# A change to a kernel

A Trainium2 kernel in raw Bass. Each change is traced through the code before it is run; then its result is given, and at the end why.

## The inputs

From the reference program:

~~~python
D_MODEL = 1024
BATCH = 1
SEQ = 512
DEPTH = 1
HEAD_DIM = 64
A_HEADS = 8
A_Q_RANK = 256
A_V_LATENT = 128
IDX_HEADS = 8
IDX_DIM = 64
B_HEADS = 8
D_FF = 2816
MAX_TOPK = 256
Q_BLOCK = 128
ROPE_THETA = 10000.0
EPS = 1e-6
A_WIDTH = A_HEADS * HEAD_DIM
B_WIDTH = B_HEADS * HEAD_DIM
IN_SPLITS = (A_Q_RANK, HEAD_DIM, A_V_LATENT, IDX_DIM, IDX_HEADS,
             B_WIDTH, B_WIDTH, B_WIDTH, D_MODEL, D_MODEL)
IN_COLS = sum(IN_SPLITS)
CHUNK = 64
D_MIX = D_MODEL
M_HEADS = 4
M_WIDTH = D_MIX // 2
M_HEAD_DIM = M_WIDTH // M_HEADS
CONV_WIDTH = 4
A_HEADS_2 = 4
A_WIDTH_2 = D_MIX - M_WIDTH
A_HEAD_DIM = A_WIDTH_2 // A_HEADS_2
A_QK_DIM = A_HEAD_DIM // 2
IN_SIZES = (2 * M_WIDTH, M_WIDTH, M_WIDTH, M_HEADS, M_HEADS, A_WIDTH_2, A_WIDTH_2, A_WIDTH_2)
IN_COLS_2 = sum(IN_SIZES)
IN_SPLITS_2 = tuple(int(s) for s in np.cumsum(IN_SIZES)[:-1])
N_GROUPS = 4
EXPERTS_PER_GROUP = 8
N_EXPERTS = N_GROUPS * EXPERTS_PER_GROUP
TOP_K = 2
D_EXPERT = D_MODEL // 2
def setup_inputs(seed=0):
    out = dict(first_inputs(seed))
    for name, value in second_inputs(seed + 1).items():
        if name != "x":
            out[name + "_2"] = value
    return out
def setup_inputs(seed=0):
    import zlib
    import numpy as np
    out = dict(_drawn_inputs(seed))
    spreads = {}
    factors = {'g_cq': 3.033,
     'g_q_a': 5.344,
     'g_k_a': 6.546,
     'g_ffn2': 3.176,
     'norm1_w_2': 2.833,
     'b_igate_2': 64.0,
     'conv_b_2': 37.592,
     'm_norm_w_2': 40.44,
     'q_norm_w_2': 5.538,
     'k_norm_w_2': 5.764,
     'lambda_k1_2': 64.0,
     'a_norm_w_2': 33.112,
     'b_group_2': 29.056,
     'b_expert_2': 39.336,
     'norm2_w_2': 8.0}
    for name, (base, spread) in spreads.items():
        noise = np.random.default_rng([zlib.crc32(name.encode()), seed]).standard_normal(out[name].shape)
        drawn = base * np.exp(spread * noise) if base else spread * noise
        out[name] = __import__('jax').numpy.asarray(drawn.astype(out[name].dtype))
    for name, factor in factors.items():
        out[name] = (out[name] * factor).astype(out[name].dtype)
    return out
~~~

## The kernel

This version passes the check below. Parts that the changes do not touch are left out, as marked.

~~~python
import collections
import contextlib
import functools
import itertools
import numpy as np
import concourse.bass as bass
from concourse import mybir
F32 = mybir.dt.float32
F32R = mybir.dt.float32r
I32 = mybir.dt.int32
ALU = mybir.AluOpType
ACT = mybir.ActivationFunctionType
# ... lines 13 to 16 left out
CAP = 1024
NSTAGE, NSPLIT, AHEAD = 5, 4, 2
NB = 32
BLK = 64
NX = 15
# ... lines 22 to 24 left out
    at = 0
# ... lines 26 to 62 left out
class Step:
    def __init__(self, kind, **what):
        self.kind = kind
        self.key = self.unit = self.bank = self.y = self.gain = None
        self.n = self.m = self.k = self.i = 0
        for name in what:
            object.__setattr__(self, name, what[name])
class Use:
    def __init__(self, t, before, at):
        self.t, self.before, self.at = t, before, at
class Ring:
    def __init__(self, tiles):
        self.slots = collections.deque([t, None, n] for n, t in enumerate(tiles))
    def take(self, until):
        t, before, at = self.slots.popleft()
        self.slots.append([t, until, at])
        return Use(t, before, at)
# ... lines 80 to 82 left out
    def take(self, until, n=None):
        if n is None:
            n = self.turn = (self.turn + 1) % len(self.t)
        before, self.until[n] = self.until[n], until
        return Use(self.t[n], before, n)
class Unit:
    pass
# ... lines 90 to 93 left out
        self.sems, self.n, self.at, self.real, self.engine = {}, {}, {}, False, None
# ... lines 95 to 98 left out
    def did(self, stream, *key, by=1):
        name = stream if by == 16 else self.OWN.get(stream, self.engine)
        n = self.n[name] = self.n.get(name, 0) + by
        if not self.real:
            assert (stream,) + key not in self.at, (stream, key)
            self.at[(stream,) + key] = name, n
        assert self.at[(stream,) + key] == (name, n)
        return self.sem(name), by
    def after(self, stream, *key):
        if not self.real:
            return None, 1
        name, n = self.at[(stream,) + key]
        return self.sem(name), n
class Nothing:
    def then_inc(self, sem, by):
        return self
# ... lines 115 to 117 left out
    def wait_ge(self, sem, value):
        if self.e is not None and self.passed.get(id(sem), 0) < value:
            self.passed[id(sem)] = value
            self.e.wait_ge(sem, value)
# ... lines 122 to 125 left out
    def activation(self, *a, **k):
        return self.e.activation(*a, **k) if self.e is not None else Nothing()
    def preload_act_table_set(self, *a, **k):
        return self.e.preload_act_table_set(*a, **k) if self.e is not None else Nothing()
    def tensor_tensor(self, *a, **k):
        return self.e.tensor_tensor(*a, **k) if self.e is not None else Nothing()
    def tensor_scalar(self, *a, **k):
        return self.e.tensor_scalar(*a, **k) if self.e is not None else Nothing()
    def scalar_tensor_tensor(self, *a, **k):
        return self.e.scalar_tensor_tensor(*a, **k) if self.e is not None else Nothing()
# ... lines 136 to 143 left out
    def max(self, *a, **k):
        return self.e.max(*a, **k) if self.e is not None else Nothing()
# ... lines 146 to 157 left out
def build(nc, A, out):
    with contextlib.ExitStack() as ctx:
        counts = Counts(nc, ctx)
        did, after = counts.did, counts.after
        place = [(nc.sbuf_base + 63) // 64 * 64]
        names = [0]
        def sb(shape, dt=F32, name="t"):
            names[0] += 1
            size = int(np.prod(shape[1:])) * 4
            t = nc.alloc_sbuf_tensor_at(f"{name}_{names[0]}", shape, dt, offset=place[0])
            place[0] += (size + 63) // 64 * 64
            assert place[0] <= nc.sbuf_usable_end, (name, place[0], nc.sbuf_usable_end)
            return t
        def pair(shape, name="t"):
            return sb(shape, F32R, name + "H"), sb(shape, F32R, name + "L")
        def twice(size, name):
            at = place[0]
            t = sb([128, size], F32, name)
            return t, nc.alloc_sbuf_tensor_at(name + "L", [128, size], F32R, offset=at)
        def ring(n, shape, name):
            return Ring([sb(shape, F32, name) for _ in range(n)])
        banks = Banks([ctx.enter_context(nc.psum_tensor(f"bank{i}", [128, 512], F32)) for i in range(8)])
        x_place = place[0]
        xT = sb([128, 8, 512], F32, "xT")
# ... lines 182 to 189 left out
        rn, rcol = sb([128, 512], F32, "rn"), sb([128, 4, 4], F32, "rcol")
        mark0 = place[0]
        top_end = nc.sbuf_usable_end // 64 * 64 - 6144
        rstage = nc.alloc_sbuf_tensor_at("rstage", [128, len(RMATS) * 128], F32, offset=nc.sbuf_usable_end // 64 * 64 - 16384)
        moe_top = top_end - 4096 * NMOE
# ... lines 195 to 203 stand in the diff
        def col(name, k=0):
            at = COLS[name][0] + k
            return cols[:, at:at + 1]
        def mat(name):
            return mats[:, MATS.index(name), :]
        def wcols(name, c0, n, k0=0, K=8):
            v = A[name].rearrange("(k p) n -> p k n", p=128)
            return v[:, k0:k0 + K, c0:c0 + n]
        stages, highs = Ring(stage), Ring(wH)
        units = []
        ahead = [AHEAD]
        def unit(parts, k, n, until, whole=False):
# ... lines 216 to 228 left out
        def dense(steps, key, parts, K, act, until, ready=None, n=None):
            s = Step("dense", key=key, K=K, act=act, ready=ready)
            s.unit = unit([(0, parts)], K, 128, ("mm",) + key)
            s.bank = banks.take(until, n)
            steps.append(s)
            return s.bank
        def rows(steps, name, part, n, act, until, kk, b4=None):
            s = Step("rows", key=(name,), n=n, act=act, k=kk)
            s.unit = unit([(0, part(kk))], 2, n, ("mm", name, kk))
            s.banks = b4 or [banks.take((until, tt), tt) for tt in range(4)]
            steps.append(s)
# ... lines 240 to 246 stand in the diff
        def factor_columns(steps, gain, n=None):
            steps.append(Step("columns", gain=gain, bank=banks.take(("rcol", gain), n)))
        class Chunk:
# ... lines 250 to 257 left out
            def norm(self, steps, n=None):
# ... lines 259 to 264 left out
        def operand(steps, gain, k, ready):
            steps.append(Step("operand", gain=gain, k=k, ready=ready))
            steps.append(Step("square", gain=gain, k=k, ready=ready))
        def barrier(steps, *events):
            steps.append(Step("barrier", events=events))
# ... lines 270 to 316 stand in the diff
        W0 = [0, 128, 384, 768]
        REG = [(0, 0, 0), (1, 0, 512), (2, 0, 1024), (1, 384, 896)]
        PARTS = ((0, 0, 512), (1, 512, 512), (2, 1024, 256))
        def mixer1():
# ... lines 321 to 358 left out
            sg, mt = ring(4, [128, 512], "sg"), ring(2, [128, 512], "mt")
            M.mg = mg = pair([128, 8, 512], "mg")
            assert place[0] <= top_end - 4096
            high = itertools.cycle((4, 5, 6, 7))
            filled, left = [0], []
            def gate(n=None):
# ... lines 365 to 422 left out
            def b1(hd):
# ... lines 424 to 749 left out
            M.raw, cv = sb([128, 515], F32, "raw"), ring(2, [128, 512], "cv")
# ... lines 751 to 1046 left out
                        t = [nc.alloc_sbuf_tensor_at(f"stage_moe{n}{part}", [128, 1024], dt, offset=moe_top + 4096 * n) for part, dt in (("", F32), ("L", F32R))]
# ... lines 1048 to 1057 left out
        def moe():
# ... lines 1059 to 1166 left out
            def sums(a, b):
                for i in range(a, b):
                    M.yy.append(stages.take(("sum", i % 4, i // 4)))
                    add(Step("sum", n=i % 4, k=i // 4, t=M.yy[-1].t[0]))
# ... lines 1171 to 1225 left out
        def pe_program(pe):
            def mm3(o, a, b, start, stop, skip=False):
                pe.matmul(o, a[0], b[0], start=start, stop=False, skip_group_check=skip)
                pe.matmul(o, a[0], b[1], start=False, stop=False, skip_group_check=skip)
                return pe.matmul(o, a[1], b[0], start=False, stop=stop, skip_group_check=skip)
# ... lines 1231 to 1237 left out
            def free(use):
                if use.before:
                    pe.wait_ge(*after(*use.before))
            def dense(s):
                u, o = s.unit, s.bank.t
                pe.wait_ge(*after("w_lo", u.i))
                free(s.bank)
                if s.ready and s.ready not in ("norm", "ha"):
                    pe.wait_ge(*after(*s.ready))
                for k in range(s.K):
                    if s.ready == "norm":
                        pe.wait_ge(*after("h", s.gain, k))
                    if s.ready == "ha":
                        pe.wait_ge(*after("ha", k))
                    t = mm3(o[:, :], (u.H[:, k, :], u.L[:, k, :]), (s.act[0][:, k, :], s.act[1][:, k, :]), k == 0, k == s.K - 1)
                t.then_inc(*did("mm", *s.key))
            def dense_pair(s):
                for d, k0, k1 in ((0, 0, 7), (1, 0, 7), (0, 7, 8), (1, 7, 8)):
# ... lines 1256 to 1262 left out
                    if k1 == 8:
                        t.then_inc(*did("mm", *g.key))
            def down(s):
                free(s.bank)
                for k, (u, j) in enumerate(s.chunks):
# ... lines 1268 to 1274 stand in the diff
                pe.wait_ge(*after("mats_in",))
                free(s.bank)
                pe.matmul(s.bank.t[:, :], mat("ones"), acc[:, :], start=True, stop=True).then_inc(*did("nx", s.gain))
            def columns(s):
                pe.wait_ge(*after("nr", s.gain))
# ... lines 1280 to 1298 left out
            def chunk_turn(s):
                if s.rope:
# ... lines 1301 to 1309 stand in the diff
                    elif s.kind == "dense":
                        dense(s)
                    elif s.kind == "down":
                        down(s)
# ... lines 1314 to 1316 left out
            def mixer1_stage(steps, M):
                for s in steps:
# ... lines 1319 to 1376 left out
                    elif s.kind == "b1":
                        c, po = n // 2, slice(64 * (n % 2), 64 * (n % 2) + 64)
                        pe.wait_ge(*after("qk", c, 1))
                        for j in range(4):
                            bk, off, _ = REG[j]
# ... lines 1382 to 1387 left out
                    elif s.kind == "b2":
                        pe.wait_ge(*after("sp", n))
                        for j in range(4):
                            bk, off, _ = REG[j]
# ... lines 1392 to 1657 left out
        def act_program(act):
            state = {"table": None, "unit": 0}
            def table(name):
                if state["table"] != name:
                    state["table"] = name
                    act.preload_act_table_set(SETS[name])
            def free(use):
                if use.before:
                    act.wait_ge(*after(*use.before))
# ... lines 1667 to 1670 left out
            def weights_to(n):
                while state["unit"] <= min(n, M3.main - 1):
                    if not units[state["unit"]].whole:
                        round_weights(units[state["unit"]])
                    state["unit"] += 1
# ... lines 1676 to 1681 left out
            def norm(s):
# ... lines 1683 to 1720 left out
            def chunk_turn(s):
# ... lines 1722 to 1727 left out
                act.activation(s.out[0], s.y.t[:, :], ACT.Copy, scale=s.scale).then_inc(*did("chi", *s.key))
            def split_rows(s):
                name = s.key[0]
                act.wait_ge(*after("mm", name, 3))
# ... lines 1732 to 1741 stand in the diff
                        act.activation(rmats[:, :, :].rearrange("p a b -> p (a b)"), rstage[:, :], ACT.Copy)
# ... lines 1743 to 1749 stand in the diff
                        weights_for(s.unit)
                    elif s.kind == "gate_r":
                        act.wait_ge(*after("gate_r", *key))
                        table("silu")
                        act.activation(s.sg.t[:, :], s.sg.t[:, :], ACT.Silu).then_inc(*did("silu", *key))
                    elif s.kind == "gated":
                        act.wait_ge(*after("hf", *key))
                        act.activation(s.hid[0][:, s.m, :], s.hf.t[:, :], ACT.Copy).then_inc(*did("hidh", *key))
# ... lines 1758 to 2120 left out
        def dve_program(dve):
            state = {"unit": 0, "rt": 1}
            def free(use):
                if use.before:
                    dve.wait_ge(*after(*use.before))
# ... lines 2126 to 2128 left out
            def weights_to(n):
                while state["unit"] <= min(n, M3.main - 1):
                    if not units[state["unit"]].whole:
                        remainder(units[state["unit"]])
                    state["unit"] += 1
# ... lines 2134 to 2139 left out
            def low(L, src, H, scale=1.0):
                if scale == 1.0:
                    return dve.tensor_tensor(L, src, H.bitcast(F32), ALU.subtract)
                return dve.scalar_tensor_tensor(L, src, scale, H.bitcast(F32), ALU.mult, ALU.subtract)
            def columns(s):
# ... lines 2145 to 2171 left out
            def chunk_turn(s):
# ... lines 2173 to 2184 left out
                low(s.out[1], y[:, :], s.out[0], s.scale).then_inc(*did("c", *key))
            def split_rows(s):
                name = s.key[0]
                for tt in range(4):
                    dve.wait_ge(*after("hi_" + name, tt))
                    dve.scalar_tensor_tensor(s.out[1][:, tt, :], s.banks[tt].t[:, :], rcol[:, tt, 0:1], s.out[0][:, tt, :].bitcast(F32),
# ... lines 2191 to 2196 stand in the diff
                dve.tensor_scalar(ang[:, :], ang[:, :], col("inv_freq"), None, ALU.mult).then_inc(*did("ra", 1))
                dve.wait_ge(*after("ra", 1))
                magic = 12582912.0
                dve.tensor_scalar(nn[:, :], ang[:, :], float(1 / (2 * np.pi)), magic, ALU.mult, ALU.add).then_inc(*did("ra", 2))
                dve.wait_ge(*after("ra", 2))
                dve.tensor_scalar(nn[:, :], nn[:, :], magic, None, ALU.subtract).then_inc(*did("ra", 3))
# ... lines 2203 to 2205 left out
                for j, c in enumerate((c1, c2, c3)):
                    dve.wait_ge(*after("ra", 3 + j))
                    dve.scalar_tensor_tensor(ang[:, :], nn[:, :], -c, ang[:, :], ALU.mult, ALU.add).then_inc(*did("ra", 4 + j))
                dve.wait_ge(*after("ra", 6))
                dve.tensor_scalar(ang[:, :], ang[:, :], 3.1415925, -3.1415925, ALU.min, ALU.max).then_inc(*did("angle"))
                dve.wait_ge(*after("half_sin",))
                dve.tensor_tensor(cs[:, :], cs[:, :], cs[:, :], ALU.mult).then_inc(*did("ra", 7))
                dve.wait_ge(*after("ra", 7))
# ... lines 2214 to 2226 stand in the diff
                        weights_for(s.unit)
                    elif s.kind == "gate_r":
                        dve.wait_ge(*after("mm", "gate", *key))
                        dve.wait_ge(*after("nr", key[0]))
                        free(s.sg)
                        dve.tensor_tensor(s.sg.t[:, :], s.bank.t[:, :], rn[:, :], ALU.mult).then_inc(*did("gate_r", *key))
                    elif s.kind == "gated":
                        dve.wait_ge(*after("mm", "up", *key))
                        free(s.hf)
                        dve.tensor_tensor(s.hf.t[:, :], s.bu.t[:, :], rn[:, :], ALU.mult).then_inc(*did("up_r", *key))
                        dve.wait_ge(*after("silu", *key))
                        dve.wait_ge(*after("up_r", *key))
                        dve.tensor_tensor(s.hf.t[:, :], s.hf.t[:, :], s.sg.t[:, :], ALU.mult).then_inc(*did("hf", *key))
# ... lines 2240 to 2346 left out
                        dve.tensor_tensor(s.gt.t[:, :], s.bank.t[:, :], rn[:, :], ALU.mult).then_inc(*did("gt", n))
# ... lines 2348 to 2539 left out
                then(dve.tensor_tensor(R["lg"][:, :, :], s.bank.t[:, 0:144].rearrange("p (a n) -> p a n", a=4), wide(rcol[:, :, 0], [128, 4, 36]), ALU.mult), "lg")
                dve.wait_ge(*after("br",))
                then(dve.tensor_tensor(R["lg"][:, :, :], R["lg"][:, :, :], wide(R["br"][:, :], [128, 4, 36], 1), ALU.add))
# ... lines 2543 to 2607 left out
                then(dve.tensor_copy(M.pair[:, :], tf), "pair")
# ... lines 2609 to 2660 left out
                            dve.tensor_tensor(xt[:, tt, 512 * c:512 * c + 512], s.banks[i].t[:, :], xt[:, tt, 512 * c:512 * c + 512], ALU.add).then_inc(*did("add", n, i))
# ... lines 2662 to 2664 left out
            def moe_stage(steps, M):
                for s in steps:
# ... lines 2667 to 2675 left out
                    elif s.kind == "table":
                        shares(M)
                        indices(s, M)
                        last = R["B"][:, :, NB - 2:NB + NX]
# ... lines 2680 to 2688 left out
                        dve.tensor_copy(M.up[BLK:2 * BLK, 1:2], M.ws[0:BLK, 1:2]).then_inc(*did("up"))
# ... lines 2690 to 2710 left out
            for k in range(8):
                square(Step("square", gain="g_ffn1", k=k))
            ffn_stage(ffn1)
            mixer1_stage(mix1, M1)
            ffn_stage(ffn2)
# ... lines 2716 to 2725 stand in the diff
                        n += 1
                    if s.kind == "rope_tables":
                        pool.dma_start(posi[:, :], A["positions"].partition_broadcast(128).rearrange("p a n -> p (a n)")).then_inc(*did("pos_in", by=16))
                    elif s.kind == "barrier":
                        for e in s.events:
                            pool.wait_ge(*after(*e))
            def mixer1_stage(steps, M):
# ... lines 2733 to 2739 stand in the diff
                        pool.dma_start(gate_d[n], s.gt.t[:, :]).then_inc(*did("gst%d" % (n % 2), n, by=16))
                    elif s.kind == "load_gate":
                        pool.wait_ge(*after("gst%d" % (n % 2), n))
                        pool.wait_ge(*after("mm", "logits", 30))
                        if s.sg.before:
                            pool.wait_ge(*after(*s.sg.before))
                        pool.dma_start(s.sg.t[:, :], gate_d[n]).then_inc(*did("sg%d" % s.sg.at, n, by=16))
# ... lines 2747 to 2803 left out
        def sp_program(sp):
            def load(u, reg=None):
                if u.raw.before:
                    sp.wait_ge(*after(*u.raw.before))
                for n, (at, src) in enumerate(u.parts):
                    src = src(reg) if callable(src) else src
                    a, b = src.shape[-2], src.shape[-1]
                    last = n == len(u.parts) - 1
# ... lines 2812 to 2856 left out
        for program, done in ((sp_program, "sync_done"), (pe_program, "matmul_done"), (act_program, "scalar_done"),
                              (dve_program, "vector_done"), (pool_program, "gpsimd_done")):
# ... lines 2859 to 2881 left out
    def twice(v):
        return np.concatenate([v.reshape(-1), v.reshape(-1)])[:, None]
# ... lines 2884 to 2924 left out
~~~

## The check

Each version is built for the chip and then run in the instruction-level simulator with its race detector on. The run must end, and the outputs must be finite and agree with the reference within bounds. A version can fail by a data race, a semaphore race, a deadlock, NaN or inf, wrong values, a read of memory that it has not written, or a refusal by the build. The simulator fills memory that was never written with NaN and refuses most reads of bytes that still belong to an earlier tile. The race detector takes semaphore waits and drains, with what follows from them, as order. Queue order serves between TensorE's matmuls and transposes, except in the row-tile case below; on another engine it does not order a compute instruction's write after an earlier compute instruction's read, whatever the distance. It also counts as data races, when nothing orders them, two engines on one PSUM bank and 32-partition quadrant, reads included; two matmuls from different row tiles of one tiling mode into one bank and quadrant; and two Pool instructions in which different Q7 cores both read or both write the same 16 partitions, the cores being counted from each operand's start partition. A wait on an engine's compute instruction covers its earlier compute instructions. Most reads of SBUF or PSUM bytes last written under another tensor's name are refused, padding included.

## Change 1, to the kernel above

~~~diff
--- before.py
+++ after.py
@@ -195,9 +195,9 @@
         acc = nc.alloc_sbuf_tensor_at("acc", [128, 512], F32, offset=top_end)
         xsq = [nc.alloc_sbuf_tensor_at(f"xsq{k}", [128, 512], F32, offset=top_end + 2048 + 2048 * k) for k in range(2)]
         cs, sn = [nc.alloc_sbuf_tensor_at(n, [128, 512], F32, offset=top_end - 4096 + 2048 * k) for k, n in enumerate(("cs", "sn"))]
-        ang, nn = [nc.alloc_sbuf_tensor_at(n, [128, 512], F32, offset=top_end - 18432 + 2048 * k) for k, n in enumerate(("ang", "nn"))]
-        posi = nc.alloc_sbuf_tensor_at("posi", [128, 512], I32, offset=top_end - 14336)
-        zero = nc.alloc_sbuf_tensor_at("zero", [128, 1024], F32, offset=top_end - 22528)
+        ang, nn = [nc.alloc_sbuf_tensor_at(n, [128, 512], F32, offset=top_end - 14336 + 2048 * k) for k, n in enumerate(("ang", "nn"))]
+        posi = nc.alloc_sbuf_tensor_at("posi", [128, 512], I32, offset=top_end - 6144)
+        zero = nc.alloc_sbuf_tensor_at("zero", [128, 1024], F32, offset=top_end - 14336)
         h_rows = nc.dram_tensor("token_rows", (512, 1024), F32).ap()
         y_pairs = nc.dram_tensor("pair_results", (1024, 1024), F32).ap()
         gate_d = nc.dram_tensor("gates", (16, 128, 512), F32).ap()
@@ -240,7 +240,7 @@
             return s.banks
         def rings(ny=3, nsq=2):
             return ring(nsq, [128, 512], "sq"), ring(2, [128, 512], "rr"), ring(ny, [128, 512], "y")
-        RN_USED = {"g_ffn1": None, "g_mix": ("up_r", "g_ffn1", 1, 10), "g_ffn2": ("gt", 15), "norm1": ("up_r", "g_ffn2", 1, 10),
+        RN_USED = {"g_ffn1": None, "g_mix": ("up_r", "g_ffn1", 0, 3), "g_ffn2": ("gt", 15), "norm1": ("up_r", "g_ffn2", 0, 3),
                    "norm2": ("cy", "aqk", 3, 1)}
         def factor_row(steps, gain):
             steps.append(Step("norm", gain=gain, bank=banks.take(("nln", gain))))
@@ -270,47 +270,128 @@
         def ffn(gate, up, down, gain, nxt):
             place[0] = mark0
             steps = []
-            hid = pair([128, 11, 512], "hid")
-            sg, hf = ring(2, [128, 512], "sg"), ring(3, [128, 512], "hf")
-            for half in range(2):
-                for m in range(11):
-                    c0, key = (half * 11 + m) * 128, (gain, half, m)
-                    first = half == m == 0
-                    s = Step("gated", key=key, hid=hid, m=m)
-                    s.sg, s.hf = sg.take(("hf",) + key), hf.take(("hid",) + key)
-                    s.bg = dense(steps, ("gate",) + key, wcols(gate, c0, 128), 8, h, ("gate_r",) + key, "norm" if first else None)
-                    if first:
-                        steps[-1].gain = gain
-                    else:
-                        steps.append(Step("gate_r", key=key, sg=s.sg, bank=s.bg))
-                    s.bu = dense(steps, ("up",) + key, wcols(up, c0, 128), 8, h, ("up_r",) + key)
-                    if first:
-                        factor_row(steps, gain)
-                        steps.append(Step("gate_r", key=key, sg=s.sg, bank=s.bg))
-                    steps.append(s)
-                    if gain == "g_ffn1" and half == 0 and m == 2:
+            hid_at = place[0]
+            hid = pair([128, 8, 512], "hid")
+            hn = [nc.alloc_sbuf_tensor_at(f"hn{gain}{j}", [128, 4, 512], F32, offset=hid_at + 16384 * j + 8192) for j in range(2)]
+            sg, hf = ring(2, [128, 512], "sg"), ring(2, [128, 512], "hf")
+            begun = ("hf", gain, 0, 0)
+            stages.slots.append([twice(CAP, "stage_ffn"), begun, NSTAGE])
+            highs.slots.append([sb([128, CAP], F32R, "wH_ffn"), begun, NSPLIT])
+            half_h = Ring([sb([128, 512], F32R, "gH") for _ in range(2)])
+            s23, s14 = Ring([twice(1024, "s23")]), Ring([twice(1024, "s14") for _ in range(2)])
+            tmp = Ring([sb([128, 2, 256], F32, "tmp") for _ in range(2)])
+            ops = {}
+            for name in ("T1", "T2", "T3"):
+                raw, low = twice(1024, name)
+                high = sb([128, 1024], F32R, name + "H")
+                ops[name] = [x[:, :].rearrange("p (k n) -> p k n", k=4) for x in (high, low, raw)]
+            for name, top, c in (("B11", 0, 0), ("T4", 0, 256), ("B21", 1, 0), ("B22", 1, 256)):
+                ops[name] = [h[j][:, 4 * top:4 * top + 4, c:c + 256] for j in range(2)] + [hn[top][:, :, c:c + 256]]
+            assert place[0] <= top_end - 14336
+            def new_set(i, k, m):
+                w = Unit()
+                w.key = key = (gain, i, k)
+                c0 = m * 128
+                w.g = unit([(0, wcols(gate, c0, 128))], 8, 128, ("wp",) + key + (4,), whole=True)
+                w.u = unit([(0, wcols(up, c0, 128))], 8, 128, ("wp",) + key + (2,), whole=True)
+                w.s23, w.s14 = s23.take(("wp",) + key + (7,)), s14.take(("wp",) + key + (3,))
+                w.h23, w.h14 = highs.take(("wp",) + key + (7,)), highs.take(("wp",) + key + (3,))
+                w.hu, w.hg = highs.take(("wp",) + key + (2,)), half_h.take(("wp",) + key + (4,))
+                return w
+            def wino(w, k, last):
+                s = Step("wino", key=w.key, w=w, m=k, hid=hid, ops=ops, next=None, prev=last, upto=None)
+                s.b6, s.b7 = banks.take(("c6",) + w.key), banks.take(("g0",) + w.key)
+                s.b5, s.b1 = banks.take(("up1",) + w.key), banks.take(("hf",) + w.key)
+                s.sg, s.hf = sg.take(("hf",) + w.key), hf.take(("hid",) + w.key)
+                s.tmp = tmp.take(("up1",) + w.key)
+                steps.append(s)
+                return s
+            def plain(m):
+                c0, key = m * 128, (gain, 0, m)
+                first = m == 0
+                s = Step("gated", key=key, hid=hid, m=m)
+                s.sg, s.hf = sg.take(("hf",) + key), hf.take(("hid",) + key)
+                s.bg = dense(steps, ("gate",) + key, wcols(gate, c0, 128), 8, h, ("gate_r",) + key, "norm" if first else None)
+                if first:
+                    steps[-1].gain = gain
+                u = unit([(0, wcols(up, c0, 128))], 8, 128, ("mm", "up") + key)
+                w = new_set(0, 4, 4) if m == 3 else None
+                if m == 1:
+                    for k in range(4):
+                        steps.append(Step("hn", gain=gain, k=k, hn=hn))
+                elif m == 2:
+                    steps.append(Step("tsum", gain=gain, ops=ops, hn=hn, name="T1"))
+                    steps.append(Step("tsum", gain=gain, ops=ops, hn=hn, name="T3"))
+                elif m == 3:
+                    steps.append(Step("prep", w=w))
+                if not first:
+                    steps.append(Step("gate_r", key=key, sg=s.sg, bank=s.bg))
+                d = Step("dense", key=("up",) + key, K=8, act=h, ready=None, unit=u, bank=banks.take(("up_r",) + key))
+                s.bu = d.bank
+                steps.append(d)
+                if first:
+                    factor_row(steps, gain)
+                    steps.append(Step("gate_r", key=key, sg=s.sg, bank=s.bg))
+                if m == 1:
+                    for k in range(4, 8):
+                        steps.append(Step("hn", gain=gain, k=k, hn=hn))
+                elif m == 2:
+                    steps.append(Step("tsum", gain=gain, ops=ops, hn=hn, name="T2"))
+                    steps.append(Step("tsum", gain=gain, ops=ops, hn=hn, name="T4"))
+                steps.append(s)
+                if m == 2:
+                    if gain == "g_ffn1":
                         steps.append(Step("operands"))
-                    if gain == "g_ffn1" and half == 1 and m == 2:
-                        steps.append(Step("rope_tables"))
+                    for name in ("T2", "T3", "T1"):
+                        steps.append(Step("tsplit", gain=gain, ops=ops, name=name))
+                return w
+            m0 = 0
+            w = None
+            for i, K in enumerate((8, 7, 7)):
+                last = None
+                for k in range(K):
+                    if i == 0 and k < 4:
+                        w = plain(k)
+                        continue
+                    if i == 0 and k == 4:
+                        for name in ("B11", "T4", "B22", "B21"):
+                            steps.append(Step("tsplit", gain=gain, ops=ops, name=name))
+                    last = wino(w, k, last)
+                    if k < K - 1:
+                        last.next = w = new_set(i, k + 1, m0 + k + 1)
                 chunks = []
+                downs = []
                 for m in range(8):
-                    key = (gain, half, m)
-                    s = Step("down", key=key, gain=gain, i=half, m=m, hid=hid)
-                    while len(chunks) < 11 * m + 11:
-                        c, n = len(chunks), min(8, 88 - len(chunks))
+                    key = (gain, i, m)
+                    s = Step("down", key=key, gain=gain, i=i, m=m, hid=hid, K=K)
+                    while len(chunks) < K * m + K:
+                        c, n = len(chunks), min(8, 8 * K - len(chunks))
                         parts = []
-                        for m2 in range(c // 11, (c + n - 1) // 11 + 1):
-                            k0, k1 = max(0, c - 11 * m2), min(11, c + n - 11 * m2)
-                            parts.append(((11 * m2 + k0 - c) * 128, wcols(down, m2 * 128, 128, half * 11 + k0, k1 - k0)))
-                        u = unit(parts, n, 128, ("mm", "down", gain, half, (c + n - 1) // 11))
+                        for m2 in range(c // K, (c + n - 1) // K + 1):
+                            k0, k1 = max(0, c - K * m2), min(K, c + n - K * m2)
+                            parts.append(((K * m2 + k0 - c) * 128, wcols(down, m2 * 128, 128, m0 + k0, k1 - k0)))
+                        u = unit(parts, n, 128, ("mm", "down", gain, i, (c + n - 1) // K))
+                        if not chunks:
+                            last.upto = u.i + 1
+                            steps.append(Step("wino_end", last=last))
                         chunks += [(u, j) for j in range(n)]
-                    s.chunks = chunks[11 * m:11 * m + 11]
+                    s.chunks = chunks[K * m:K * m + K]
                     s.bank = b = banks.take(("x",) + key)
                     steps.append(s)
                     steps.append(Step("add_x", key=key, bank=b, m=m, by=0.5, ready=("mm", "down") + key))
-                    if half == 1:
+                    if i == 2:
                         operand(steps, nxt, m, ("x",) + key)
-                    steps.append(Step("ahead", unit=s.chunks[10][0]))
+                    steps.append(Step("ahead", unit=s.chunks[-1][0]))
+                    if gain == "g_ffn1" and i == 1 and m == 1:
+                        steps.append(Step("rope_tables"))
+                    if i < 2 and m == 6:
+                        downs.append(len(steps))
+                m0 += K
+                if i < 2:
+                    w = new_set(i + 1, 0, m0)
+                    steps.insert(downs[0], Step("prep", w=w))
+            for r, n in ((stages, NSTAGE), (highs, NSPLIT)):
+                r.slots = collections.deque(x for x in r.slots if x[2] != n)
             if gain == "g_ffn1":
                 barrier(steps, ("zeros", 7))
             return steps
@@ -1268,7 +1349,7 @@
                     pe.wait_ge(*after("w_lo", u.i))
                     if s.m == 0:
                         pe.wait_ge(*after("hid", s.gain, s.i, k))
-                    t = mm3(s.bank.t[:, :], (u.H[:, j, :], u.L[:, j, :]), (s.hid[0][:, k, :], s.hid[1][:, k, :]), k == 0, k == 10)
+                    t = mm3(s.bank.t[:, :], (u.H[:, j, :], u.L[:, j, :]), (s.hid[0][:, k, :], s.hid[1][:, k, :]), k == 0, k == s.K - 1)
                 t.then_inc(*did("mm", "down", *s.key))
             def norm(s):
                 pe.wait_ge(*after("acc", s.gain, 7))
@@ -1301,9 +1382,44 @@
                     pe.wait_ge(*(after("cg", *s.key) if s.gain is not None else after("cy", *s.key)))
                     free(s.bank3)
                     pe.matmul(s.bank3.t[:, :], mat("perm"), s.y.t[:, :], start=True, stop=True).then_inc(*did("cperm", *s.key))
+            def seventh(s, n, high, low, b, bank, more=False):
+                for k in range(4):
+                    at = slice(128 * k, 128 * k + 128)
+                    t = mm3(bank.t[:, 0:256], (high[:, at], low[:, at]), (b[0][:, k, :], b[1][:, k, :]), k == 0 and not more, k == 3, skip=True)
+                t.then_inc(*did("wp", *s.key, n))
+            def wino(s):
+                w, key, gain, o = s.w, s.key, s.key[0], s.ops
+                pe.wait_ge(*after("l23", *key))
+                pe.wait_ge(*after("tl", gain, "T2"))
+                free(s.b6)
+                seventh(s, 6, w.h23.t[:, 0:512], w.s23.t[1][:, 0:512], o["T2"], s.b6)
+                pe.wait_ge(*after("tl", gain, "T3"))
+                free(s.b7)
+                seventh(s, 7, w.h23.t[:, 512:1024], w.s23.t[1][:, 512:1024], o["T3"], s.b7)
+                pe.wait_ge(*after("l14", *key))
+                pe.wait_ge(*after("tl", gain, "T1"))
+                free(s.b5)
+                seventh(s, 5, w.h14.t[:, 0:512], w.s14.t[1][:, 0:512], o["T1"], s.b5)
+                pe.wait_ge(*after("lu", *key))
+                pe.wait_ge(*after("tl", gain, "B11"))
+                free(s.b1)
+                seventh(s, 1, w.hu.t[:, 0:512], w.u.raw.t[1][:, 0:512], o["B11"], s.b1)
+                pe.wait_ge(*after("lg", *key))
+                pe.wait_ge(*after("tl", gain, "T4"))
+                pe.wait_ge(*after("w7", *key))
+                seventh(s, 4, w.hg.t[:, :], w.g.raw.t[1][:, 512:1024], o["T4"], s.b7, more=True)
+                pe.wait_ge(*after("tl", gain, "B22"))
+                pe.wait_ge(*after("w5", *key))
+                seventh(s, 3, w.h14.t[:, 512:1024], w.s14.t[1][:, 512:1024], o["B22"], s.b5, more=True)
+                pe.wait_ge(*after("tl", gain, "B21"))
+                pe.wait_ge(*after("g1", *key))
+                pe.wait_ge(*after("u2", *key))
+                seventh(s, 2, w.hu.t[:, 512:1024], w.u.raw.t[1][:, 512:1024], o["B21"], s.b1, more=True)
             def ffn_stage(steps):
                 for s in steps:
-                    if s.kind == "norm":
+                    if s.kind == "wino":
+                        wino(s)
+                    elif s.kind == "norm":
                         norm(s)
                     elif s.kind == "columns":
                         columns(s)
@@ -1732,10 +1848,68 @@
                 act.wait_ge(*after("rcol", s.gain))
                 for tt in range(4):
                     act.activation(s.out[0][:, tt, :], s.banks[tt].t[:, :], ACT.Copy, scale=rcol[:, tt, 0:1]).then_inc(*did("hi_" + name, tt))
+            def high_g(w):
+                act.wait_ge(*after("land%d" % w.g.raw.at, w.g.i))
+                free(w.hg)
+                act.activation(w.hg.t[:, :], w.g.raw.t[0][:, 512:1024], ACT.Copy).then_inc(*did("hg", *w.key))
+            def high_23(w):
+                act.wait_ge(*after("s3", *w.key))
+                act.wait_ge(*after("s2", *w.key))
+                free(w.h23)
+                act.activation(w.h23.t[:, :], w.s23.t[0][:, :], ACT.Copy).then_inc(*did("h23", *w.key))
+            def high_14(w):
+                act.wait_ge(*after("s1", *w.key))
+                act.wait_ge(*after("s4", *w.key))
+                free(w.h14)
+                act.activation(w.h14.t[:, :], w.s14.t[0][:, :], ACT.Copy).then_inc(*did("h14", *w.key))
+            def high_u(w):
+                act.wait_ge(*after("land%d" % w.u.raw.at, w.u.i))
+                free(w.hu)
+                act.activation(w.hu.t[:, :], w.u.raw.t[0][:, :], ACT.Copy).then_inc(*did("hu", *w.key))
+            def high_hid(s):
+                act.wait_ge(*after("hf", *s.key))
+                act.activation(s.hid[0][:, s.m, :], s.hf.t[:, :], ACT.Copy).then_inc(*did("hidh", *s.key))
+            def wino(s):
+                key, w = s.key, s.next
+                if s.prev:
+                    high_hid(s.prev)
+                if w:
+                    high_g(w)
+                act.wait_ge(*after("wp", *key, 6))
+                free(s.tmp)
+                act.activation(s.tmp.t[:, 0, :], s.b6.t[:, 0:256], ACT.Copy).then_inc(*did("c6", *key))
+                if w:
+                    high_23(w)
+                table("silu")
+                act.wait_ge(*after("g1", *key))
+                act.activation(s.sg.t[:, 256:512], s.sg.t[:, 256:512], ACT.Silu).then_inc(*did("silu1", *key))
+                if w:
+                    high_14(w)
+                    high_u(w)
+                else:
+                    weights_to(s.upto)
+                act.wait_ge(*after("g0", *key))
+                act.activation(s.sg.t[:, 0:256], s.sg.t[:, 0:256], ACT.Silu).then_inc(*did("silu0", *key))
             def ffn_stage(steps):
                 for s in steps:
                     key = s.key
-                    if s.kind == "norm":
+                    if s.kind == "wino":
+                        wino(s)
+                    elif s.kind == "wino_end":
+                        high_hid(s.last)
+                    elif s.kind == "prep":
+                        high_g(s.w)
+                        high_23(s.w)
+                        high_14(s.w)
+                        high_u(s.w)
+                    elif s.kind == "tsplit":
+                        if s.name in ("T1", "T2", "T3"):
+                            act.wait_ge(*after("ts", s.gain, s.name))
+                        else:
+                            act.wait_ge(*after("ts", s.gain, "T4"))
+                            act.wait_ge(*after("mm", "up", s.gain, 0, 3))
+                        act.activation(s.ops[s.name][0], s.ops[s.name][2], ACT.Copy).then_inc(*did("th", s.gain, s.name))
+                    elif s.kind == "norm":
                         norm(s)
                     elif s.kind == "operands":
                         act.wait_ge(*after("rstage",))
@@ -1743,7 +1917,7 @@
                         act.activation(rident[:, :], mat("ident"), ACT.Copy)
                         act.activation(rones[:, :], mat("ones"), ACT.Copy).then_inc(*did("operands"))
                     elif s.kind == "down":
-                        weights_to(s.chunks[10][0].i)
+                        weights_to(s.chunks[-1][0].i)
                     elif s.kind == "ahead":
                         weights_for(s.unit)
                     elif s.kind == "dense":
@@ -2191,6 +2365,7 @@
                                              ALU.mult, ALU.subtract).then_inc(*did(name, tt))
             def rope_tables():
                 dve.wait_ge(*after("pos_in",))
+                dve.wait_ge(*after("zeros", 7))
                 dve.wait_ge(*after("mats_in",))
                 dve.tensor_copy(ang[:, :], posi[:, :]).then_inc(*did("ra", 0))
                 dve.wait_ge(*after("ra", 0))
@@ -2214,13 +2389,121 @@
                 dve.tensor_scalar(cs[:, :], cs[:, :], -2.0, 1.0, ALU.mult, ALU.add).then_inc(*did("ra", 8))
                 dve.wait_ge(*after("sin",))
                 dve.tensor_scalar(sn[:, :], sn[:, :], col("sgn"), None, ALU.mult).then_inc(*did("rope"))
+            def sum_2(w):
+                dve.wait_ge(*after("s1", *w.key))
+                dve.wait_ge(*after("land%d" % w.u.raw.at, w.u.i))
+                free(w.s23)
+                dve.tensor_tensor(w.s23.t[0][:, 0:512], w.s14.t[0][:, 0:512], w.u.raw.t[0][:, 0:512], ALU.subtract).then_inc(*did("s2", *w.key))
+            def sum_4(w):
+                dve.wait_ge(*after("s2", *w.key))
+                free(w.s14)
+                dve.tensor_tensor(w.s14.t[0][:, 512:1024], w.u.raw.t[0][:, 512:1024], w.s23.t[0][:, 0:512], ALU.subtract).then_inc(*did("s4", *w.key))
+            def low_23(w):
+                dve.wait_ge(*after("h23", *w.key))
+                dve.wait_ge(*after("s4", *w.key))
+                low(w.s23.t[1][:, :], w.s23.t[0][:, :], w.h23.t[:, :]).then_inc(*did("l23", *w.key))
+            def low_14(w):
+                dve.wait_ge(*after("h14", *w.key))
+                low(w.s14.t[1][:, :], w.s14.t[0][:, :], w.h14.t[:, :]).then_inc(*did("l14", *w.key))
+            def low_u(w):
+                dve.wait_ge(*after("hu", *w.key))
+                dve.wait_ge(*after("s3", *w.key))
+                low(w.u.raw.t[1][:, :], w.u.raw.t[0][:, :], w.hu.t[:, :]).then_inc(*did("lu", *w.key))
+            def low_g(w):
+                dve.wait_ge(*after("hg", *w.key))
+                dve.wait_ge(*after("s1", *w.key))
+                low(w.g.raw.t[1][:, 512:1024], w.g.raw.t[0][:, 512:1024], w.hg.t[:, :]).then_inc(*did("lg", *w.key))
+            def first_tokens(s):
+                dve.wait_ge(*after("wp", *s.key, 2))
+                dve.wait_ge(*after("silu0", *s.key))
+                dve.tensor_tensor(s.hf.t[:, 0:256], s.b1.t[:, 0:256], s.sg.t[:, 0:256], ALU.mult).then_inc(*did("hf", *s.key))
+            def low_hid(s):
+                dve.wait_ge(*after("hidh", *s.key))
+                low(s.hid[1][:, s.m, :], s.hf.t[:, :], s.hid[0][:, s.m, :]).then_inc(*did("hid", *s.key))
+            def wino(s):
+                key, w = s.key, s.next
+                c, d = s.tmp.t[:, 0, :], s.tmp.t[:, 1, :]
+                if s.prev:
+                    first_tokens(s.prev)
+                if w:
+                    low_g(w)
+                if s.prev:
+                    low_hid(s.prev)
+                dve.wait_ge(*after("c6", *key))
+                dve.wait_ge(*after("wp", *key, 7))
+                dve.tensor_tensor(d, s.b7.t[:, 0:256], c, ALU.add).then_inc(*did("w7", *key))
+                if w:
+                    sum_2(w)
+                    sum_4(w)
+                dve.wait_ge(*after("wp", *key, 5))
+                dve.wait_ge(*after("w7", *key))
+                dve.tensor_tensor(d, s.b5.t[:, 0:256], d, ALU.add).then_inc(*did("w5", *key))
+                if w:
+                    low_23(w)
+                dve.wait_ge(*after("wp", *key, 1))
+                dve.wait_ge(*after("w5", *key))
+                free(s.sg)
+                dve.tensor_tensor(s.sg.t[:, 256:512], s.b1.t[:, 0:256], d, ALU.add).then_inc(*did("g1", *key))
+                dve.tensor_tensor(c, s.b1.t[:, 0:256], c, ALU.add).then_inc(*did("u2", *key))
+                if w:
+                    low_14(w)
+                dve.wait_ge(*after("wp", *key, 4))
+                dve.wait_ge(*after("u2", *key))
+                dve.tensor_tensor(s.sg.t[:, 0:256], s.b7.t[:, 0:256], c, ALU.add).then_inc(*did("g0", *key))
+                if w:
+                    low_u(w)
+                else:
+                    weights_to(s.upto)
+                dve.wait_ge(*after("wp", *key, 3))
+                free(s.hf)
+                dve.tensor_tensor(s.hf.t[:, 256:512], s.b5.t[:, 0:256], c, ALU.add).then_inc(*did("up1", *key))
+                dve.wait_ge(*after("up1", *key))
+                dve.wait_ge(*after("silu1", *key))
+                dve.tensor_tensor(s.hf.t[:, 256:512], s.hf.t[:, 256:512], s.sg.t[:, 256:512], ALU.mult).then_inc(*did("second", *key))
+            def token_sum(s):
+                o, (top, bottom) = s.ops, s.hn
+                a, b = (slice(None), slice(None), slice(0, 256)), (slice(None), slice(None), slice(256, 512))
+                if s.name == "T1":
+                    dve.wait_ge(*after("hn", s.gain, 3))
+                    t = dve.tensor_tensor(o["T1"][2], top[b], top[a], ALU.subtract)
+                elif s.name == "T3":
+                    dve.wait_ge(*after("hn", s.gain, 7))
+                    t = dve.tensor_tensor(o["T3"][2], bottom[b], top[b], ALU.subtract)
+                elif s.name == "T2":
+                    dve.wait_ge(*after("ts", s.gain, "T1"))
+                    t = dve.tensor_tensor(o["T2"][2], bottom[b], o["T1"][2], ALU.subtract)
+                else:
+                    dve.wait_ge(*after("ts", s.gain, "T2"))
+                    t = dve.tensor_tensor(top[b], bottom[a], o["T2"][2], ALU.subtract)
+                t.then_inc(*did("ts", s.gain, s.name))
             def ffn_stage(steps):
                 for s in steps:
                     key = s.key
-                    if s.kind == "columns":
+                    if s.kind == "wino":
+                        wino(s)
+                    elif s.kind == "wino_end":
+                        first_tokens(s.last)
+                        low_hid(s.last)
+                    elif s.kind == "prep":
+                        sum_2(s.w)
+                        sum_4(s.w)
+                        low_g(s.w)
+                        low_23(s.w)
+                        low_14(s.w)
+                        low_u(s.w)
+                    elif s.kind == "hn":
+                        dve.wait_ge(*after("nr", s.gain))
+                        dve.scalar_tensor_tensor(s.hn[s.k // 4][:, s.k % 4, :], xT[:, s.k, :], col(s.gain, s.k), rn[:, :], ALU.mult, ALU.mult).then_inc(*did("hn", s.gain, s.k))
+                    elif s.kind == "tsum":
+                        token_sum(s)
+                    elif s.kind == "tsplit":
+                        o = s.ops[s.name]
+                        dve.wait_ge(*after("th", s.gain, s.name))
+                        low(o[1], o[2], o[0]).then_inc(*did("tl", s.gain, s.name))
+                    elif s.kind == "columns":
                         columns(s)
                     elif s.kind == "down":
-                        weights_to(s.chunks[10][0].i)
+                        weights_to(s.chunks[-1][0].i)
                     elif s.kind == "ahead":
                         weights_for(s.unit)
                     elif s.kind == "dense":
@@ -2716,10 +2999,25 @@
             mixer2_stage(mix2, M2)
             moe_stage(experts, M3)
         def pool_program(pool):
+            def sums(w):
+                g, u, gain = w.g.raw.t[0], w.u.raw.t[0], w.key[0]
+                pool.wait_ge(*after("hf", gain, 0, 0))
+                pool.wait_ge(*after("land%d" % w.g.raw.at, w.g.i))
+                if w.s14.before:
+                    pool.wait_ge(*after(*w.s14.before))
+                pool.tensor_tensor(w.s14.t[0][:, 0:512], g[:, 0:512], g[:, 512:1024], ALU.add).then_inc(*did("s1", *w.key))
+                pool.wait_ge(*after("land%d" % w.u.raw.at, w.u.i))
+                if w.s23.before:
+                    pool.wait_ge(*after(*w.s23.before))
+                pool.tensor_tensor(w.s23.t[0][:, 512:1024], u[:, 0:512], g[:, 0:512], ALU.subtract).then_inc(*did("s3", *w.key))
             def ffn_stage(steps):
                 n = 0
                 for s in steps:
-                    if s.kind == "gated" and s.key[0] == "g_ffn1" and n < 8:
+                    if s.kind in ("prep", "wino"):
+                        w = s.w if s.kind == "prep" else s.next
+                        if w:
+                            sums(w)
+                    if s.kind in ("gated", "wino") and s.key[0] == "g_ffn1" and n < 8:
                         pool.wait_ge(*after("zero",))
                         pool.wait_ge(*after("hid", *s.key))
                         pool.dma_start(y_pairs[128 * n:128 * n + 128, :], zero[:, :]).then_inc(*did("zeros", n, by=16))
@@ -2733,7 +3031,7 @@
                 for s in steps:
                     n = s.n
                     if s.kind == "load_wuv":
-                        pool.wait_ge(*after("mm", "down", "g_ffn1", 1, 7))
+                        pool.wait_ge(*after("mm", "down", "g_ffn1", 2, 7))
                         pool.dma_start(M.wuvF[:, :, :], A["w_uv_a"].rearrange("h c d -> c h d")).then_inc(*did("wuv_in", by=16))
                     elif s.kind == "gate":
                         pool.wait_ge(*after("gt", n))
~~~

### Trace

1. The hunks, in order.
 - Placement: `ang`, `nn`, `posi` and `zero` move; `zero` now shares bytes with `ang` and `nn`.
 - `RN_USED`: events become `up_r` of (0, 3).
 - `ffn`: `hid` shrinks to 8 rows and `hn` aliases its rows 4-7. The stage and high rings each gain a slot. Three parts of 8, 7 and 7 replace two of 11, and all but four column blocks use seven half-size products.
 - PE: `down` ends at `s.K - 1`; `seventh` and `wino` are new, with banks b6, b7, b5 and b1.
 - ACT: `high_*`, `wino`, `prep`, `tsplit`.
 - DVE: a wait on zeros 7, weight sums, low parts, `wino`, token sums.
 - Pool: `sums` (events s1, s3); zero stores now also follow `wino` steps.
 - Pool `load_wuv`: its wait becomes (2, 7).

2. Placement. `zero` covers top_end-14336 to -10240, exactly `ang` plus `nn`. Could `ang` overwrite a zero store's source? `dve.wait_ge(*after("zeros", 7))` precedes the first write to `ang`. Stores: 4 `gated` and 4 `wino` steps in part 0 give n = 0..7, so event 7 exists. `posi` sits at -6144..-4096 and `rstage` begins at -10240; `len(RMATS)` is not printed, so they may overlap. Pool's posi load comes after its wait on hid(0, 7), which follows ACT's later hidh, itself after the `rstage` copy on ACT. That covers the overlap.

3. `rn`. Are there readers later than up_r(0, 3)? `hn` reads it at m = 1 and gate_r(0, 3) comes earlier on DVE. The `wino` steps use tokens already scaled. The wait on up_r(0, 3) covers the earlier DVE instructions.

4. The algebra. Pool makes s1 = g0+g1 and s3 = u0-g0; DVE makes s2 = s1-u0 and s4 = u1-s2. Token sums: T1 = top b - top a, T3 = bottom b - top b, T2 = bottom b - T1, T4 = bottom a - T2. Then g1 = P1+P6+P7+P5, g0 = P7+P4+(P1+P6), up second = P5+P3+(P1+P6), up first = P1+P2. These are Winograd's identities, with the sign of T4 folded in. T4 overwrites `top[b]` after waiting on ts T2, which covers the T1 and T3 reads.

5. Shared banks. P4 is added into b7 after w7, P3 into b5 after w5, and P2 into b1 after g1 and u2. Each partial sum is read before PE returns to its bank, and each second group continues with start false. The Trainium skill's PSUM page says a matmul without `first_mm` accumulates where the bits are set; the first group set them over the same 256 columns. The sums hold.

6. `hn` under `hid`. hid row 4 high covers `hn[0]` row 0. Could ACT overwrite it before `tsplit` has read it? hidh(0, 4) waits hf, which waits wp 2, which PE issues after the tl events, and each tl waits its th. Both ACT's and DVE's reads are therefore complete. hid low over `hn[1]` follows hidh and the same chain.

7. Rings at the start. Plain units are 0..7, and the first whole units are 8 and 9, in the slots of units 2 and 3 (six stage slots). h23 of set 4 takes unit 3's high, h14 takes unit 4's, hu takes unit 5's. All those matmuls precede up3 on PE, so `prep` can finish before up3. The lines of `unit` are left out.

8. Pool against DVE, first wino trip (gain g_ffn1, k = 4). Pool's loop runs `sums(w)` with `w = s.next`, set 5. It then enters `if s.kind in ("gated", "wino") and s.key[0] == "g_ffn1" and n < 8`. The four gated steps left n = 4, so it executes `pool.wait_ge(*after("hid", *s.key))` for hid(g_ffn1, 0, 4). Is hid(0, 4) produced by DVE in the same trip? It is not: DVE's wino(4) ends at the `second` product and has no `low_hid` for itself. That comes one trip later, through `s.prev`.

9. DVE, trip k = 5, where prev is 4 and next is set 6, since `if k < K - 1: last.next = w = new_set(i, k + 1, ...)` with K = 8. The order is `first_tokens(s.prev)`, then `low_g(w)`, then `low_hid(s.prev)`. `low_g` holds `dve.wait_ge(*after("s1", *w.key))`, that is s1(g_ffn1, 0, 6). Only `low_hid`, issued behind that wait, makes hid(0, 4).

10. Who makes s1(0, 6)? Pool's `sums`, called with set 6 in Pool's step for wino(5). Pool reaches it only after the wait of step 8 on hid(0, 4). So Pool waits for hid(0, 4), DVE stands at s1(0, 6) before it, and s1(0, 6) lies behind Pool's wait. Could an earlier increment satisfy either wait? `did` records a running count per semaphore and `after` returns that exact count. Compute increments go by 1 on an engine's or `OWN` name and DMA increments on their own stream name. hid(0, 4) therefore needs the count that this very `low_hid` produces, and s1(0, 6) needs Pool's later sum. `wait_ge` skips a wait only when one at least as large has already been passed. The waits are real.

11. Does the plain part escape the same pattern? For gated(0, 3), hid is made in that step itself, and `prep` precedes it on Pool and DVE alike, so n = 3 completes. The cycle first closes at n = 4, on every schedule. In g_ffn2 the store branch is off, but the run does not get there.

12. The remaining places, briefly. `down` uses K chunks with `k == s.K - 1`, consistent with the `chunks` slices. The new Pool operands are SBUF fp32 tiles, and s1 and s3 write different tensors. `load_wuv` names the last down event of part 2, which exists. No second fault is apparent in them.

13. Weighing: step 10's cycle between Pool and DVE depends on neither timing nor data, and no printed line breaks it. No race or wrong value was found ahead of it. The forecast is that the run stops in the first feed-forward block, with Pool waiting on hid of block 4 and DVE on s1 of block 6, and the other engines stalling behind them.

Verdict before the run: it deadlocks (chance of passing: 3 in 100).

### Result

The version deadlocked.

~~~text
DeadlockException: Deadlock detected!
simulate(): machine quiescent with 42 timeline(s) still parked — deadlock:
  core 0 I-15870: parked on SemWait { wait: SyncWait { sync_type: semaphore, id: 146, ant_name: Some("gpsimd_done"), wait_mode: sem_ge_imm, wait_value: Some(7), wait_reg: None }, receive_overhead_ns: 4 }
  core 0 I-19892: parked on SemWait { wait: SyncWait { sync_type: semaphore, id: 146, ant_name: Some("gpsimd_done"), wait_mode: sem_ge_imm, wait_value: Some(6), wait_reg: None }, receive_overhead_ns: 7 }
  core 0 I-25406: parked on SemWait { wait: SyncWait { sync_type: semaphore, id: 112, ant_name: Some("vector_done"), wait_mode: sem_ge_imm, wait_value: Some(72), wait_reg: None }, receive_overhead_ns: 8 }
  core 0 I-3023: parked on SemWait { wait: SyncWait { sync_type: semaphore, id: 112, ant_name: Some("vector_done"), wait_mode: sem_ge_imm, wait_value: Some(73), wait_reg: None }, receive_overhead_ns: 29 }
[cut]
~~~

## Trying a fix

Steps 8 to 10 found this cycle. `gpsimd_done` 6 is DVE's wait on s1(0, 6), 7 fits ACT's on s3(0, 6); `vector_done` 72 fits Pool's hid(0, 4), 73 PE's w7(0, 5). The list is cut. Pacing must use an event its trip reaches without later sums: `up1`.

~~~diff
--- before.py
+++ after.py
@@ -3020,5 +3020,5 @@
                     if s.kind in ("gated", "wino") and s.key[0] == "g_ffn1" and n < 8:
                         pool.wait_ge(*after("zero",))
-                        pool.wait_ge(*after("hid", *s.key))
+                        pool.wait_ge(*after("up1" if s.kind == "wino" else "hid", *s.key))
                         pool.dma_start(y_pairs[128 * n:128 * n + 128, :], zero[:, :]).then_inc(*did("zeros", n, by=16))
                         n += 1
~~~

In trip 4 DVE reaches `up1` with only set 5's sums, which Pool issues before its wait; the same holds in later trips, so the cycle opens. All eight zero stores remain. `up1` of (0, 7) follows `low_hid` of block 6 and thus ACT's `rstage` copy, so the `posi` load stays ordered. The remaining risk is a second fault hidden behind the stop, in the later parts, in g_ffn2 or in the left-out lines. Chance of passing: 77 in 100.

The patched version passed the check.

The run confirms that the wait on `up1` opens the cycle and that nothing behind it fails the check; the patched version was not run on a chip. The reading of the counts above rests partly on left-out lines: the printed sums alone make s1(0, 6) the fifth count of `gpsimd_done`, so 6 and 7 for s1(0, 6) and s3(0, 6) assume one earlier Pool instruction that is not printed. The patch cures the fault: all eight zero stores stay, and no part of the change is given up. The code shows another place, not run: in DVE's `wino`, `low_hid(s.prev)` could stand before `low_g(w)`.

## Why change 1 failed

The rule comes from the code: `after` returns the exact count of one producer, and each engine's program issues its waits in order, so a wait also holds back all that its engine issues later. Before the change each `gated` step made its own hid and Pool made no weight sums there, so nothing that DVE needed for that hid stood behind Pool's wait. The same waits would hang a chip (not run).

The trace in hindsight. The forecast was right. Steps 8 to 10 decided it, and they hold. Recounted: four gated steps leave n = 4; K = 8 gives set 6 as next in the trip for block 5; in step 7, units 8 and 9 over six stage slots fall on those of units 2 and 3, and five highs give h23, h14 and hu those of units 3, 4 and 5. Step 7 rests on `unit`, whose lines are left out. The failing run settles only the cycle; the algebra, shared banks and aliasing were not reached to the end in it, though the patched version, which differs only in the event that Pool awaits before a zero store in a `wino` step, clears them in the simulator.

To carry over. When a change software-pipelines one engine so that a result is produced a trip later, check each other engine's wait on that result: work that the later trip needs before it makes that result must not stand behind the wait in the waiting engine's queue.
